# A change to a kernel

A Trainium2 kernel in raw Bass. Each change is traced through the code before it is run; then its result is given, and at the end why.

## The inputs

From the reference program:

~~~python
D_MODEL = 1024
BATCH = 1
SEQ = 1024
DEPTH = 1
N_META = 16
MIX_WIDTH = D_MODEL
ATTN_WIDTH = MIX_WIDTH // 2
POOL_WIDTH = MIX_WIDTH - ATTN_WIDTH
ATTN_HEAD_DIM = 64
ATTN_HEADS = ATTN_WIDTH // (2 * ATTN_HEAD_DIM)
ATTN_VALUE_DIM = 2 * ATTN_HEAD_DIM
POOL_WINDOWS = (2, 4, 8, 16)
POOL_GROUPS = len(POOL_WINDOWS)
POOL_GROUP_DIM = POOL_WIDTH // POOL_GROUPS
IN_WIDTH = 3 * ATTN_WIDTH + POOL_WIDTH
N_EXPERTS = 16
EXPERT_CAPACITY_FACTOR = 2
D_FF = 2048
ROPE_THETA = 10000.0
Q_BLOCK = 128
EPS = 1e-6
kernel_name = "hymba_diffattn_pool_ecmoe_block"
_drawn_inputs = setup_inputs
def setup_inputs(seed: int = 0) -> dict:
    key = jax.random.key(seed)
    ks = jax.random.split(key, 20)
    f32 = jnp.float32
    nrm = lambda k, shape, s: jax.random.normal(k, shape, f32) * s
    gain = lambda k, shape: 1.0 + 0.01 * jax.random.normal(k, shape, f32)
    return {
        "x": nrm(ks[0], (BATCH, SEQ, D_MODEL), 1.0),
        "meta_tokens": nrm(ks[1], (N_META, D_MODEL), 1.0),
        "ln1_g": gain(ks[2], (DEPTH, D_MODEL)),
        "w_in": nrm(ks[3], (DEPTH, D_MODEL, IN_WIDTH), D_MODEL ** -0.5),
        "q_norm_g": gain(ks[4], (DEPTH, ATTN_HEAD_DIM)),
        "k_norm_g": gain(ks[5], (DEPTH, ATTN_HEAD_DIM)),
        "lambda_q1": nrm(ks[6], (DEPTH, ATTN_HEAD_DIM), 0.1),
        "lambda_k1": nrm(ks[7], (DEPTH, ATTN_HEAD_DIM), 0.1),
        "lambda_q2": nrm(ks[8], (DEPTH, ATTN_HEAD_DIM), 0.1),
        "lambda_k2": nrm(ks[9], (DEPTH, ATTN_HEAD_DIM), 0.1),
        "subln_g": gain(ks[10], (DEPTH, ATTN_VALUE_DIM)),
        "pool_w": nrm(ks[11], (DEPTH, POOL_GROUPS, POOL_GROUP_DIM, POOL_GROUP_DIM), POOL_GROUP_DIM ** -0.5),
        "pool_scale": gain(ks[12], (DEPTH, POOL_WIDTH)),
        "w_out": nrm(ks[13], (DEPTH, MIX_WIDTH, D_MODEL), MIX_WIDTH ** -0.5),
        "ln2_g": gain(ks[14], (DEPTH, D_MODEL)),
        "w_router": nrm(ks[15], (DEPTH, D_MODEL, N_EXPERTS), D_MODEL ** -0.5),
        "w_gate": nrm(ks[16], (DEPTH, N_EXPERTS, D_MODEL, D_FF), D_MODEL ** -0.5),
        "w_up": nrm(ks[17], (DEPTH, N_EXPERTS, D_MODEL, D_FF), D_MODEL ** -0.5),
        "w_down": nrm(ks[18], (DEPTH, N_EXPERTS, D_FF, D_MODEL), D_FF ** -0.5),
    }
def setup_inputs(seed=0):
    import zlib
    import numpy as np
    out = dict(_drawn_inputs(seed))
    spreads = {}
    factors = {'ln1_g': 4.781,
     'q_norm_g': 8.0,
     'k_norm_g': 7.616,
     'lambda_q1': 11.607,
     'lambda_k2': 22.328,
     'subln_g': 64.0,
     'pool_scale': 21.987,
     'ln2_g': 18.195}
    for name, (base, spread) in spreads.items():
        noise = np.random.default_rng([zlib.crc32(name.encode()), seed]).standard_normal(out[name].shape)
        drawn = base * np.exp(spread * noise) if base else spread * noise
        out[name] = __import__('jax').numpy.asarray(drawn.astype(out[name].dtype))
    for name, factor in factors.items():
        out[name] = (out[name] * factor).astype(out[name].dtype)
    return out
~~~

## The kernel

This version passes the check below. Parts that the changes do not touch are left out, as marked.

~~~python
from contextlib import ExitStack
import numpy as np
import concourse.bass as bass
from concourse import mybir
F32 = mybir.dt.float32
F32R = mybir.dt.float32r
BF16 = mybir.dt.bfloat16
U32 = mybir.dt.uint32
I32 = mybir.dt.int32
ACT = mybir.ActivationFunctionType
ALU = mybir.AluOpType
AX = mybir.AxisListType
P = 128
# ... lines 14 to 16 left out
L = SEQ + META
KD = D // P
NT = -(-L // P)
HEADS = 4
DH = 64
DV = 2 * DH
GROUPS = 4
# ... lines 24 to 30 left out
SCALE = DH ** -0.5
ROWS = [min(P, L - P * t) for t in range(NT)]
CHUNK3 = [(3 * P * c, sum(ROWS[3 * c:3 * c + 3])) for c in range(NT // 3)]
OFF = (0, 348, 694)
WID = (348, 346, 346)
CHS, CHW = 346, 348
LS = 3 * CHW
KEY0 = [OFF[c] + P * j for c in range(3) for j in range(3)]
KEYS = [(P, P, WID[c] - 2 * P)[j] for c in range(3) for j in range(3)]
KPOS = [CHW * c + OFF[c] - CHS * c + P * j for c in range(3) for j in range(3)]
PADW = 8
LP = L + 2 * PADW
ROUNDS = -(-CAP // 8)
SLOT = 8 * 512
FT = FF // P
RAW, CUT = 4, 3
CG, CD = FF // 256, D // 256
CH = CG + CD
TILES = 2 * CH
SMALL = 204160
# ... lines 51 to 58 stand in the diff
def constants():
    c = np.zeros((P, C_END), np.float32)
# ... lines 61 to 67 stand in the diff
        count = np.minimum(t + w // 2, L) - np.maximum(t - w // 2, 0)
        edge = (w / count).astype(np.float32)
        c[:, C_EDGE + 16 * g:C_EDGE + 16 * g + 8] = edge[:8]
        c[:, C_EDGE + 16 * g + 8:C_EDGE + 16 * g + 16] = edge[-8:]
    half = DH // 2
    freq = np.float32(10000.0) ** (-np.arange(half, dtype=np.float32) / np.float32(half))
    ang = t.astype(np.float32)[None, :] * freq[p % half][:, None]
    c[:, C_COS:C_COS + L] = np.cos(ang)
    c[:, C_SIN:C_SIN + L] = np.sin(ang) * np.where(p % DH < half, -1.0, 1.0)[:, None]
    return c
def block_kernel(nc, x, meta_tokens, ln1_g, w_in, q_norm_g, k_norm_g, lambda_q1, lambda_k1,
# ... lines 79 to 82 left out
    parts = nc.dram_tensor("parts", [2 * HEADS, 2, P, L], F32, kind="Internal").ap()
    ctx = ExitStack()
    with ctx:
        def sem(name):
            return ctx.enter_context(nc.semaphore(name))
        base = -(-nc.sbuf_base // 64) * 64
        def at(name, offset, shape, dt=F32):
            return nc.alloc_sbuf_tensor_at(name, [P] + shape, dt, offset=base + offset)
# ... lines 91 to 93 left out
        v_hi = at("v_hi", 133248, [NT, HEADS * DV], F32R)
        v_lo = at("v_lo", 151680, [NT, HEADS * DV], F32R)
        trig_r = at("trig_r", 170112, [2 * L])
        tmp_r = at("tmp_r", 178432, [9 * CHW])
        stage = [at(f"stage{i}", 190976 + i * 2784, [2, CHW], F32R) for i in (0, 1)]
# ... lines 99 to 112 left out
        def cut(region, at, n, **how):
            part = region[:, at:at + n]
            return part.rearrange("p (a b) -> p a b", **how) if how else part
        def xt(t):
            return px_r[:, t * D:(t + 1) * D] if t < NT - 1 else x_last[:, :]
        hT = mix_r[:, :].rearrange("p (k t) -> p k t", k=KD)
        w_in_sb = [slot(s).rearrange("p (k n) -> p k n", k=KD) for s in range(4)]
        cosT, sinT = trig_r[:, 0:L], trig_r[:, L:2 * L]
# ... lines 121 to 127 stand in the diff
        mixT = hT
        w_out_sb = [w[:, :].rearrange("p (k n) -> p k n", k=KD) for w in w_out_r]
        hx = [cut(out_r, i * D, D) for i in (0, 1)]
        h2 = [cut(out_r, (2 + i) * D, D) for i in (0, 1)]
        hn = [cut(out_r, (4 + i) * D, D) for i in (0, 1)]
        hnT = [cut(out_r, (6 + i) * D, D, a=KD) for i in (0, 1)]
        g2 = out_r[:, 8 * D:9 * D]
        affT = trig_r[0:E, D:D + L]
        lgT = tmp_r[0:E, 0:NT * P]
        lg = cut(tmp_r, NT * P, NT * E, a=NT)
        mv, mif, mi = (tmp_r[0:E, at:at + 8 * ROUNDS] for at in (1500, 1700, 1900))
# ... lines 139 to 157 left out
        xg_r, xgx_r, y_r, yx_r = (next_at(n, [D]) for n in ("xg", "xgx", "y", "yx"))
        xg, xgx, y_sb, yx_sb = xg_r[:, :], xgx_r[0:CAPX, :], y_r[:, :], yx_r[0:CAPX, :]
        assert place[0] <= SMALL
        nc_rest = [SMALL]
        def sb(name, shape, dt=F32):
            here = nc_rest[0]
            nc_rest[0] += -(-int(np.prod(shape[1:])) * 4 // 32) * 32
            return nc.alloc_sbuf_tensor_at(name, shape, dt, offset=base + here)
# ... lines 166 to 172 stand in the diff
        wr = sb("wr", [P, KD, E])
        g1 = sb("g1", [P, KD])
        gq = sb("gq", [P, 2])
        sg = sb("sg", [P, 2])
        psc = sb("psc", [P, GROUPS])
        lamv = sb("lamv", [P, 4, DH])
        lamj = sb("lamj", [P, DH])
        lam = sb("lam", [P, 5])
# ... lines 181 to 196 left out
        s_cst, s_trig, s_par, s_lam, s_g2 = (sem(n) for n in ("s_cst", "s_trig", "s_par", "s_lam", "s_g2"))
        s_x = [sem(f"s_x{t}") for t in range(NT)]
        s_win = [sem(f"s_win{j}") for j in range(4)]
        s_small = sem("s_small")
        s_wout = [sem("s_wout0"), sem("s_wout1")]
        s_stage = [sem("s_stage0"), sem("s_stage1")]
        s_stk = [sem("s_stk0"), sem("s_stk1")]
        v_lo_ready = sem("v_lo_ready")
        eps_set, pad_set = sem("eps_set"), sem("pad_set")
        ssq, var_ready, std_ready, xs_ready, xtr, hT_ready = (
            sem(n) for n in ("ssq", "var_ready", "std_ready", "xs_ready", "xtr", "hT_ready"))
        proj_done, proj_taken, ms_done, sw_done, rt_ready, qk_ready, sq_ready = (
            sem(n) for n in ("proj_done", "proj_taken", "ms_done", "sw_done", "rt_ready", "qk_ready",
                             "sq_ready"))
        dve_chain, pool_chain, pads_set, win_ready, pool_d = (
            sem(n) for n in ("dve_chain", "pool_chain", "pads_set", "win_ready", "pool_d"))
# ... lines 213 to 218 stand in the diff
        osq, oms, ort, o_ready = sem("osq"), sem("oms"), sem("ort"), sem("o_ready")
        s_half, h_ready = sem("s_half"), sem("h_ready")
        s_hx, s_hp = [sem("s_hx0"), sem("s_hx1")], [sem("s_hp0"), sem("s_hp1")]
        wo_done, h2_ready, ssq2, var2, std2, hn_ready, hn_tr, hnT_ready, rout_done, lgT_ready = (
            sem(n) for n in ("wo_done", "h2_ready", "ssq2", "var2", "std2", "hn_ready", "hn_tr",
                             "hnT_ready", "rout_done", "lgT_ready"))
        s_sums, s_table = [sem("s_sums0"), sem("s_sums1")], [sem("s_table0"), sem("s_table1")]
        lg_tr, lg_sub, lg_exp, aff_ready, aff_tr, ids_ready, ids_tr, route_ready = (
            sem(n) for n in ("lg_tr", "lg_sub", "lg_exp", "aff_ready", "aff_tr", "ids_ready",
                             "ids_tr", "route_ready"))
        s_w = [[sem(f"s_w{i}{h}") for h in (0, 1)] for i in range(RAW)]
        gidx_set, s_gath, s_gathx, xg_tr, xh_ready, xl_ready = (
            sem(n) for n in ("gidx_set", "s_gath", "s_gathx", "xg_tr", "xh_ready", "xl_ready"))
        hi_ready, lo_ready, tile_done, part_ready, gu_ready, silu_ready, ahi_ready = (
            sem(n) for n in ("hi_ready", "lo_ready", "tile_done", "part_ready", "gu_ready", "silu_ready",
                             "ahi_ready"))
        a_pool, a_mul, a_dve, ypart_ready, y_ready, y_tr, y_taken, gcur_set = (
            sem(n) for n in ("a_pool", "a_mul", "a_dve", "ypart_ready", "y_ready", "y_tr", "y_taken", "gcur_set"))
        sidx_set, s_scat, s_scatx, s_out = (sem(n) for n in ("sidx_set", "s_scat", "s_scatx", "s_out"))
        STEPS = HEADS * NT
        TURNS = STEPS + 3
        TRIOS = STEPS // 3
        half_turns = {s: n for n, s in enumerate([s for s in range(3, TURNS) if s % 3 < 2][:2 * NT])}
        b7_use = {}
        for s in range(TURNS):
            if s in half_turns:
                b7_use["half", half_turns[s]] = len(b7_use)
# ... lines 246 to 256 stand in the diff
            sp.dma_start(cst[:], consts[:, 0:C_COS]).then_inc(s_cst, 16)
            for t in range(NT):
                if t == 0:
                    sp.dma_start(xt(0)[0:META, :], meta_tokens).then_inc(s_x[0], 16)
                    sp.dma_start(xt(0)[META:P, :], x[0, 0:P - META, :]).then_inc(s_x[0], 16)
                else:
                    a = P * t - META
                    sp.dma_start(xt(t)[0:ROWS[t], :], x[0, a:a + ROWS[t], :]).then_inc(s_x[t], 16)
            with nc.allow_non_contiguous_dma(reason="small parameters"):
                sp.dma_start(g1[:], ln1_g.rearrange("o (k p) -> p (o k)", p=P)).then_inc(s_par, 16)
                for m in range(2):
                    at = slice(DH * m, DH * m + DH)
# ... lines 269 to 272 left out
            for j in (2, 3, 0, 1):
                sp.dma_start(w_in_sb[j], w_in[0].rearrange("(k p) n -> p k n", p=P)[:, :, 512 * j:512 * j + 512]
                             ).then_inc(s_win[j], 16)
                if j == 2:
                    sp.dma_start(trig_r[:], consts[:, C_COS:C_END]).then_inc(s_trig, 16)
# ... lines 278 to 286 left out
            for i in range(6 * HEADS):
                n, c = i // 3, i % 3
                sp.wait_ge(qk_ready, i + 1)
                sp.dma_start(parts[n, :, :, OFF[c]:OFF[c] + WID[c]].rearrange("a p t -> p a t"),
                             stage[i % 2][:, :, 0:WID[c]].bitcast(F32)).then_inc(s_stage[i % 2], 16)
            sp.wait_ge(proj_done, ITEMS)
            load_w_out(0)
            sp.wait_ge(pool_done, 3 * GROUPS)
# ... lines 295 to 359 left out
        def _(pool):
            steps = [0]
            def link(ins):
                steps[0] += 1
                ins.then_inc(pool_chain, 1)
                pool.wait_ge(pool_chain, steps[0])
            pool.memset(eps[:], EPS).then_inc(eps_set, 1)
            pool.wait_ge(xtr, NT)
            for g in range(GROUPS):
# ... lines 369 to 376 stand in the diff
                    reach = 2 ** g - 2 ** lv if lv else 2 ** g - 1
                    lo, hi = PADW - reach, PADW + L + reach
# ... lines 379 to 390 stand in the diff
                    pool.wait_ge(s_stage[i], 16 * 3 * (h + 1))
                for half in range(2):
                    at = slice(DH * half, DH * half + DH)
                    for m in range(2):
                        pool.dma_start(stk[h % 2][at, m, 0:2, :],
# ... lines 396 to 402 stand in the diff
            load_heads(2)
            pool.wait_ge(scores, 4 * NT)
            load_heads(3)
            def gather(e):
                pool.tensor_copy(gidx[:, 0:1], idx[:, 0, bass.ds(e, 1)]).then_inc(gidx_set, 1)
                pool.tensor_copy(gidx[0:CAPX, 1:2], idx[0:CAPX, 1, bass.ds(e, 1)]).then_inc(gidx_set, 1)
                pool.wait_ge(gidx_set, 2)
                pool.indirect_dma_start(xg, None, table, bass.IndirectOffsetOnAxis(ap=gidx[:, 0:1], axis=0)
# ... lines 411 to 414 left out
            def scatter(e, first):
# ... lines 416 to 422 left out
                pool.indirect_dma_start(sums, bass.IndirectOffsetOnAxis(ap=sidx[:, 0:1], axis=0), y_sb, None,
                                        compute_op=ALU.add).then_inc(s_scat, 16)
                pool.indirect_dma_start(sums, bass.IndirectOffsetOnAxis(ap=sidx[0:CAPX, 1:2], axis=0), yx_sb, None,
                                        compute_op=ALU.add).then_inc(s_scatx, 16)
                pool.sem_clear(sidx_set)
            for t in range(NT):
# ... lines 429 to 431 left out
                pool.tensor_tensor(hx[b][0:R, :], hx[b][0:R, :], hp_r[b][0:R, :], ALU.add).then_inc(h_ready, 1)
# ... lines 433 to 435 left out
            def hidden(e, c, first=False):
# ... lines 437 to 440 left out
                pool.tensor_tensor(act_f[c % 2][:], silu[c % 2][:], up, ALU.mult).then_inc(a_pool, 1)
                pool.tensor_tensor(a_bf[:, 2 * c:2 * c + 2, :], silu[c % 2][:], up, ALU.mult).then_inc(a_pool, 1)
                pool.wait_ge(ahi_ready, CG * e + c + 1)
                pool.tensor_tensor(a_hl[:, 2 * c:2 * c + 2, CAP:2 * CAP], act_f[c % 2][:],
                                   a_hl[:, 2 * c:2 * c + 2, 0:CAP].bitcast(F32), ALU.subtract).then_inc(a_pool, 1)
# ... lines 446 to 467 left out
        def _(act):
# ... lines 469 to 481 left out
            def rope_root(i):
                act.wait_ge(ms_done, i + 1)
                if i >= 2:
                    act.wait_ge(qk_ready, i - 1)
                W = WID[i % 3]
                act.activation(rt[i % 2][:, 0:W], PS[:, 4 + i % 2, 0:W], ACT.Sqrt, bias=eps[:, 0:1]).then_inc(rt_ready, 1)
            act.wait_ge(s_par, 16 * 7)
            for t in range(NT):
                act.wait_ge(proj_done, t + 1)
                act.activation(v_hi[0:KEYS[t], t, :], PS[0:KEYS[t], t % 4, :], ACT.Copy).then_inc(proj_taken, 1)
            for n in range(3 * GROUPS):
                i, g, c = G0 + n, n // 3, n % 3
                act.wait_ge(proj_done, i + 1)
                act.activation(pbuf[:, g, PADW + OFF[c]:PADW + OFF[c] + WID[c]], PS[:, i % 4, 0:WID[c]], ACT.Copy
                               ).then_inc(proj_taken, 1)
            for i in range(6 * HEADS):
                n, W, bank = i // 3, WID[i % 3], (Q0 + i) % 4
                act.wait_ge(proj_done, Q0 + i + 1)
                if i >= 2:
                    act.wait_ge(ms_done, i - 1)
                act.activation(sq[i % 2][:, 0:W], PS[:, bank, 0:W], ACT.Square).then_inc(sq_ready, 1)
                if i >= 3:
                    act.wait_ge(qk_ready, i - 2)
                    act.wait_ge(sw_done, 4 * (i - 2))
                act.activation(qg[i % 3][:, 0:W], PS[:, bank, 0:W], ACT.Identity, scale=gq[:, n % 2:n % 2 + 1]
                               ).then_inc(proj_taken, 1)
                if i:
                    rope_root(i - 1)
                if i >= 2:
                    act.wait_ge(qk_ready, i - 1)
                act.wait_ge(proj_taken, Q0 + i + 1)
                half = DH // 2
                for b in range(P // half):
                    src, dst = slice(half * b, half * b + half), slice(half * (b ^ 1), half * (b ^ 1) + half)
                    act.activation(qs_r[i % 2][dst, 0:W], qg[i % 3][src, 0:W], ACT.Copy).then_inc(sw_done, 1)
# ... lines 517 to 519 left out
            def exps(s, m):
# ... lines 521 to 527 left out
                act.activation(p[0:R, :].rearrange("p (c t) -> p c t", c=3), PS[0:R, 3 * m:3 * m + 3, 0:CHW], ACT.Exp,
# ... lines 529 to 535 left out
            def take_hi(s, b):
                R, col = ROWS[s % NT], (s % 3) * P
                act.wait_ge(tr_done, 3 * s + b + 1)
                if s % 3 == 0 and s:
                    act.wait_ge(pv_third, s - 3 + b + 1)
                act.activation(aT_hi[:, 3 * b:3 * b + 3, col:col + R],
                               PS[:, 6, 0:3 * P].rearrange("p (n r) -> p n r", n=3)[:, :, 0:R], ACT.Copy).then_inc(tr_hi, 1)
            def take_pv(j):
                h, at = j // 3, 3 * P * (j % 3)
                N = sum(ROWS[3 * (j % 3):3 * (j % 3) + 3])
                act.wait_ge(pv_third, 3 * j + 3)
                act.activation(mixT[:, h, at:at + N], PS[:, 7, 0:N], ACT.Copy).then_inc(b7_taken, 1)
            def take_pool(n):
                g, c = n // 3, n % 3
                act.wait_ge(pool_done, n + 1)
                act.activation(mixT[:, HEADS + g, OFF[c]:OFF[c] + WID[c]], PS[:, n % 4, 0:WID[c]], ACT.Identity,
# ... lines 552 to 558 left out
            for n in range(3 * GROUPS):
                take_pool(n)
            def square_o(j):
                at, W = CHUNK3[j // HEADS]
                if j >= 2:
                    act.wait_ge(oms, j - 1)
                act.activation(o_sq[j % 2][:, 0:W], mixT[:, j % HEADS, at:at + W], ACT.Square).then_inc(osq, 1)
            def root_o(j):
                W = CHUNK3[j // HEADS][1]
                act.wait_ge(oms, j + 1)
                if j >= 2:
                    act.wait_ge(o_ready, j - 1)
                act.activation(o_rt[j % 2][:, 0:W], PS[:, o_bank(j), 0:W], ACT.Sqrt, bias=eps[:, 0:1]).then_inc(ort, 1)
            for i in (0, 1):
                act.wait_ge(s_stage[i], 16 * 3 * HEADS)
            for s in range(TURNS):
                turn = 0 <= s - 2 < STEPS
                if turn:
                    take_hi(s - 2, 0)
                if s < STEPS:
                    exps(s, 0)
                if turn:
                    take_hi(s - 2, 1)
                if 0 <= s - 1 < STEPS:
                    scale_map1(s - 1)
                if s < STEPS:
# ... lines 585 to 599 stand in the diff
                act.wait_ge(hn_tr, t + 1)
                if t >= 2:
                    act.wait_ge(rout_done, t - 1)
                act.activation(hnT[t % 2][:, :, 0:R], two_banks(4).rearrange("p (k r) -> p k r", k=KD)[:, :, 0:R],
                               ACT.Copy).then_inc(hnT_ready, 1)
            def take_logits(t):
                R = ROWS[t]
                act.wait_ge(rout_done, t + 1)
# ... lines 608 to 616 stand in the diff
                if t >= 2:
                    act.wait_ge(s_table[b], 16 * (t // 2))
                    act.wait_ge(hn_tr, t - 1)
                act.activation(hn[b][0:R, :], h2[b][0:R, :], ACT.Square, accum_out=st2[0:R, 0, t:t + 1]).then_inc(ssq2, 1)
                act.wait_ge(var2, t + 1)
                act.activation(st2[0:R, 2, t:t + 1], st2[0:R, 1, t:t + 1], ACT.Sqrt).then_inc(std2, 1)
                if t:
                    take_logits(t - 1)
# ... lines 625 to 710 left out
        def _(dve):
            steps = [0]
            def count(ins):
                steps[0] += 1
                ins.then_inc(dve_chain, 1)
                return steps[0]
            def link(ins):
                dve.wait_ge(dve_chain, count(ins))
            def scale_rows(t):
                R = ROWS[t]
                dve.wait_ge(std_ready, t + 1)
                link(dve.reciprocal(st[0:R, 3, t:t + 1], st[0:R, 2, t:t + 1]))
                dve.tensor_scalar(xt(t)[0:R, :], xt(t)[0:R, :], st[0:R, 3, t:t + 1], None, ALU.mult).then_inc(xs_ready, 1)
            def take_xt(t):
                R = ROWS[t]
                dve.wait_ge(xtr, t + 1)
                for b in range(2):
                    gain = g1[:, 4 * b:4 * b + 4].unsqueeze(2).broadcast_to([P, 4, R])
                    dve.tensor_tensor(hT[:, 4 * b:4 * b + 4, P * t:P * t + R],
                                      PS[:, 2 * (t % 2) + b, :].rearrange("p (k r) -> p k r", k=4)[:, :, 0:R],
                                      gain, ALU.mult).then_inc(hT_ready, 1)
            for t in range(NT + 2):
                if t < NT:
                    R = ROWS[t]
                    dve.wait_ge(ssq, t + 1)
                    dve.tensor_scalar(st[0:R, 1, t:t + 1], st[0:R, 0, t:t + 1], 1.0 / D, EPS, ALU.mult, ALU.add
# ... lines 737 to 743 left out
            for t in range(NT):
                R = KEYS[t]
                dve.wait_ge(proj_taken, t + 1)
                dve.tensor_tensor(v_lo[0:R, t, :], PS[0:R, t % 4, :], v_hi[0:R, t, :].bitcast(F32), ALU.subtract
                                  ).then_inc(v_lo_ready, 1)
            dve.wait_ge(s_lam, 64)
            for m in range(2):
                ins = dve.tensor_tensor_reduce(lamj[:], lamv[:, 2 * m, :], lamv[:, 2 * m + 1, :], 1.0, 0.0,
                                               ALU.mult, ALU.add, lam[:, m:m + 1])
                ins.then_inc(lam_dot, 1)
                dve.wait_ge(lam_dot, m + 1)
            dve.tensor_scalar(sg[:, 1:2], sg[:, 0:1], 1.0 - LAM_INIT, None, ALU.mult)
            def pool_diff(g):
                w = WINDOWS[g]
                s = lev[(sum(range(g + 2)) - 1) % 2]
                dve.wait_ge(win_ready, g + 1)
                for a, b in ((PADW, 0), (PADW + L - 8, 8)):
                    link(dve.tensor_tensor(s[:, a:a + 8], s[:, a:a + 8], edge[:, g, b:b + 8], ALU.mult))
                dve.scalar_tensor_tensor(out=pbuf[:, g, PADW:PADW + L], in0=s[:, PADW:PADW + L], scalar=1.0 / w,
                                         in1=pbuf[:, g, PADW:PADW + L], op0=ALU.mult, op1=ALU.subtract
                                         ).then_inc(pool_d, 1)
            dve.wait_ge(s_trig, 16)
# ... lines 766 to 783 stand in the diff
            link(dve.tensor_tensor(lam[:, 4:5], lam[:, 2:3], lam[:, 3:4], ALU.subtract))
            link(dve.tensor_scalar(lam[:, 4:5], lam[:, 4:5], LAM_INIT, None, ALU.add))
            def row_max(s, m):
                R = ROWS[s % NT]
                dve.wait_ge(scores, 2 * s + m + 1)
                return count(dve.tensor_reduce(mx[0:R, s % 2, m:m + 1], PS[0:R, 3 * m:3 * m + 3, 0:CHW], AX.XY, ALU.max))
            def exp_bias(s, m, max_done):
                R, b = ROWS[s % NT], s % 2
                dve.wait_ge(dve_chain, max_done)
                dve.tensor_scalar(nb[0:R, b, m:m + 1], mx[0:R, b, m:m + 1], -SCALE, None, ALU.mult).then_inc(nb_ready, 1)
            def twice_counted(s):
                R, b = ROWS[s % NT], s % 2
                dve.wait_ge(exp_done, 2 * s + 2)
                for m, p in enumerate((probs_a[s % 3], probs_b[b])):
                    twice = p[0:R, :].rearrange("p (c t) -> p c t", c=3)[:, 1:3, 0:2]
                    done = count(dve.tensor_reduce(zs[0:R, b, 1, m:m + 1], twice, AX.XY, ALU.add))
                return done
            def row_sums(s, twice_done):
                R, b = ROWS[s % NT], s % 2
                dve.wait_ge(dve_chain, twice_done)
                link(dve.tensor_tensor(zs[0:R, b, 2, :], zs[0:R, b, 0, :], zs[0:R, b, 1, :], ALU.subtract))
                return count(dve.reciprocal(zs[0:R, b, 3, :], zs[0:R, b, 2, :]))
            def map1_factor(s, recip_done):
                R, b = ROWS[s % NT], s % 2
                dve.wait_ge(dve_chain, recip_done)
                dve.tensor_tensor(rl[0:R, b:b + 1], zs[0:R, b, 3, 1:2], lam[0:R, 4:5], ALU.mult).then_inc(rl_ready, 1)
            def difference(s):
                R, b = ROWS[s % NT], s % 2
                dve.wait_ge(map1_ready, s + 1)
                dve.scalar_tensor_tensor(out=probs_a[s % 3][0:R, :], in0=probs_a[s % 3][0:R, :],
                                         scalar=zs[0:R, b, 3, 0:1], in1=probs_b[b][0:R, :],
                                         op0=ALU.mult, op1=ALU.subtract).then_inc(diff_ready, 1)
            def take_lo(s, b):
                R, col = ROWS[s % NT], (s % 3) * P
                dve.wait_ge(tr_hi, 3 * s + b + 1)
                dve.tensor_tensor(aT_lo[:, 3 * b:3 * b + 3, col:col + R],
                                  PS[:, 6, 0:3 * P].rearrange("p (n r) -> p n r", n=3)[:, :, 0:R],
                                  aT_hi[:, 3 * b:3 * b + 3, col:col + R].bitcast(F32), ALU.subtract).then_inc(tr_lo, 1)
            def scale_o(j):
                at, W = CHUNK3[j // HEADS]
                o = mixT[:, j % HEADS, at:at + W]
                dve.wait_ge(ort, j + 1)
                link(dve.reciprocal(o_rt[j % 2][:, 0:W], o_rt[j % 2][:, 0:W]))
                dve.scalar_tensor_tensor(out=o, in0=o, scalar=sg[:, 1:2], in1=o_rt[j % 2][:, 0:W],
                                         op0=ALU.mult, op1=ALU.mult).then_inc(o_ready, 1)
            for s in range(TURNS):
                new, last, turn = s < STEPS, 0 <= s - 1 < STEPS, 0 <= s - 2 < STEPS
# ... lines 831 to 838 left out
                if turn:
                    take_lo(s - 2, 0)
                if last:
                    map1_factor(s - 1, recip_done)
                if new:
                    exp_bias(s, 1, row_max(s, 1))
                if turn:
                    take_lo(s - 2, 1)
                if last:
# ... lines 848 to 861 stand in the diff
                    dve.wait_ge(s_sums[b], 16 * (t // 2))
                dve.tensor_tensor(h2[b][0:R, :], two_banks(2 * b, R), hx[b][0:R, :], ALU.add).then_inc(h2_ready, 1)
                dve.wait_ge(ssq2, t + 1)
                dve.tensor_scalar(st2[0:R, 1, t:t + 1], st2[0:R, 0, t:t + 1], 1.0 / D, EPS, ALU.mult, ALU.add
                                  ).then_inc(var2, 1)
                dve.wait_ge(std2, t + 1)
                link(dve.reciprocal(st2[0:R, 3, t:t + 1], st2[0:R, 2, t:t + 1]))
                dve.scalar_tensor_tensor(out=hn[b][0:R, :], in0=h2[b][0:R, :], scalar=st2[0:R, 3, t:t + 1],
                                         in1=g2[0:R, :], op0=ALU.mult, op1=ALU.mult).then_inc(hn_ready, 1)
            dve.wait_ge(lg_tr, 1)
            lp = PS[:, 7, 0:NT * E].rearrange("p (t e) -> p t e", t=NT)
            link(dve.tensor_reduce(sm[:, 0, :], lp, AX.X, ALU.max))
            dve.tensor_tensor(lg, lp, sm[:, 0, :].unsqueeze(2).broadcast_to([P, NT, E]), ALU.subtract).then_inc(lg_sub, 1)
            dve.wait_ge(lg_exp, 1)
            link(dve.tensor_reduce(sm[:, 1, :], lg, AX.X, ALU.add))
            link(dve.reciprocal(sm[:, 2, :], sm[:, 1, :]))
            dve.tensor_tensor(lg, lg, sm[:, 2, :].unsqueeze(2).broadcast_to([P, NT, E]), ALU.mult).then_inc(aff_ready, 1)
            dve.wait_ge(aff_tr, 1)
            link(dve.tensor_copy(affT, PS[0:E, 0:3, :].rearrange("p b n -> p (b n)")[:, 0:L]))
            for r in range(ROUNDS):
                best = mv[:, 8 * r:8 * r + 8]
                link(dve.max(best, affT))
                link(dve.max_index(mi[:, 8 * r:8 * r + 8], best, affT))
                if r < ROUNDS - 1:
                    link(dve.match_replace(affT, best, affT, -1.0))
            dve.tensor_copy(mif, mi).then_inc(ids_ready, 1)
            dve.wait_ge(ids_tr, 1)
            for n, (dst, rows) in enumerate(((idx[:, 0, :], P), (gat[:, 0, :], P), (idx[0:CAPX, 1, :], CAPX),
                                             (gat[0:CAPX, 1, :], CAPX))):
                dve.tensor_copy(dst, PS[0:rows, 4, n * E:(n + 1) * E]).then_inc(route_ready, 1)
            def cut_lo(e, c, h):
                cols = slice(2048 * h, 2048 * h + 2048)
                dve.wait_ge(hi_ready, TILES * e + 2 * c + h + 1)
                dve.tensor_tensor(w_lo[c % CUT][:, cols], raw[c % RAW][:, cols], w_hi[c % CUT][:, cols].bitcast(F32),
                                  ALU.subtract).then_inc(lo_ready, 1)
            def sum_gu(e, n, first=False):
# ... lines 898 to 905 left out
                dve.tensor_tensor(gu[c % 2][:, n % 2, :, :], PS[:, 2 * (n % 2):2 * (n % 2) + 2, 0:CAP], low_sum[n % 2][:],
                                  ALU.add).then_inc(gu_ready, 1)
            def last_hidden(e):
# ... lines 909 to 912 left out
                dve.tensor_tensor(act_f[c % 2][:], silu[c % 2][:], up, ALU.mult).then_inc(a_mul, 1)
                dve.tensor_tensor(a_bf[:, 2 * c:2 * c + 2, :], silu[c % 2][:], up, ALU.mult)
                dve.wait_ge(ahi_ready, CG * e + c + 1)
                dve.tensor_tensor(a_hl[:, 2 * c:2 * c + 2, CAP:2 * CAP], act_f[c % 2][:],
                                  a_hl[:, 2 * c:2 * c + 2, 0:CAP].bitcast(F32), ALU.subtract).then_inc(a_dve, 1)
            def sum_y(e, t, first=False):
# ... lines 919 to 921 left out
                dve.tensor_tensor(yT[:, t, :], PS[:, 4 + t % 2, 0:CAP], ypart[t % 2][:], ALU.add).then_inc(y_ready, 1)
            def take_x(e, b):
                n = min(3, KD - 3 * b)
                ks = slice(3 * b, 3 * b + n)
                src = PS[:, 6 + b % 2, 0:n * CAP].rearrange("p (k c) -> p k c", k=n)
                dve.wait_ge(xh_ready, 3 * e + b + 1)
                dve.tensor_tensor(x_hl[:, ks, CAP:2 * CAP], src, x_hl[:, ks, 0:CAP].bitcast(F32), ALU.subtract
# ... lines 929 to 965 left out
        def _(pe):
# ... lines 967 to 976 left out
            def stats(i):
                W = WID[i % 3]
# ... lines 979 to 981 left out
                pe.matmul(PS[:, 4 + i % 2, 0:W], blk_mean, sq[i % 2][:, 0:W], start=True, stop=True).then_inc(ms_done, 1)
            def bank_free(i):
                if i >= 4:
                    pe.wait_ge(proj_taken, i - 3)
# ... lines 986 to 997 left out
            pe.wait_ge(pads_set, 2 * GROUPS)
            for n in range(3 * GROUPS):
                i, g, c = G0 + n, n // 3, n % 3
                bank_free(i)
                for k in range(KD):
                    ins = pe.matmul(PS[:, i % 4, 0:WID[c]], w_in_sb[3][:, k, P * g:P * g + P],
                                    hT[:, k, OFF[c]:OFF[c] + WID[c]], start=k == 0, stop=k == KD - 1)
                ins.then_inc(proj_done, 1)
            for i in range(6 * HEADS):
# ... lines 1007 to 1009 left out
                bank_free(Q0 + i)
                for k in range(KD):
                    ins = pe.matmul(PS[:, (Q0 + i) % 4, 0:WID[c]], w_in_sb[n % 2][:, k, P * (n // 2):P * (n // 2) + P],
                                    hT[:, k, OFF[c]:OFF[c] + WID[c]], start=k == 0, stop=k == KD - 1)
# ... lines 1014 to 1016 left out
            stats(6 * HEADS - 1)
            def score(s, m):
# ... lines 1019 to 1024 left out
                for c in range(3):
                    for n in range(2):
                        ins = pe.matmul(PS[0:R, 3 * m + c, 0:CHW], stk[b][:, m, n, P * q:P * q + R],
                                        stk[b][:, m, 2, CHS * c:CHS * c + CHW], start=n == 0, stop=n == 1)
# ... lines 1029 to 1054 left out
            def pool_product(n):
# ... lines 1056 to 1059 left out
                pe.matmul(PS[:, n % 4, 0:WID[c]], poolw[:, g, :], pbuf[:, g, PADW + OFF[c]:PADW + OFF[c] + WID[c]],
                          start=True, stop=True).then_inc(pool_done, 1)
            def half_product(n, ks):
                t, half = n // 2, n % 2
                if ks[0] == HEADS:
                    bank7_free(("half", n))
                    if n < 2:
                        pe.wait_ge(s_wout[half], 16)
                for k in ks:
                    ins = pe.matmul(PS[0:ROWS[t], 7, :], mixT[:, k, P * t:P * t + ROWS[t]], w_out_sb[half][:, k, :],
                                    start=k == HEADS, stop=k == KD - 1)
                if ks[-1] == KD - 1:
                    ins.then_inc(half_done, 1)
# ... lines 1073 to 1079 stand in the diff
            pe.wait_ge(proj_taken, ITEMS)
            for n in range(3 * GROUPS):
                pool_product(n)
            pe.wait_ge(qk_ready, 6 * HEADS)
            pe.wait_ge(pool_taken, 3 * GROUPS)
            score(0, 0)
            score(0, 1)
            for s in range(TURNS):
                turn = 0 <= s - 2 < STEPS
                if turn:
# ... lines 1090 to 1094 left out
                if turn:
# ... lines 1096 to 1100 left out
                if turn:
                    transposes(s - 2, 2)
                if s + 1 < STEPS:
                    score(s + 1, 0)
                    score(s + 1, 1)
                if s % 3 == 1 and s >= 4:
                    pv((s - 4) // 3, 0)
                for j in early_subln.get(s, ()):
# ... lines 1109 to 1114 stand in the diff
                pe.wait_ge(hn_ready, t + 1)
                if t:
                    pe.wait_ge(hnT_ready, t)
                for k in range(KD):
                    ins = pe.transpose(PS[:, 4 + k // 4, (k % 4) * P:(k % 4) * P + R],
                                       hn[t % 2][0:R, k * P:(k + 1) * P], ident[0:R, 0:R])
                ins.then_inc(hn_tr, 1)
            def router(t):
                R = ROWS[t]
                pe.wait_ge(hnT_ready, t + 1)
                if t:
                    pe.wait_ge(lgT_ready, t)
                for k in range(KD):
                    ins = pe.matmul(PS[0:E, 6, 0:R], wr[:, k, :], hnT[t % 2][:, k, 0:R], start=k == 0, stop=k == KD - 1)
                ins.then_inc(rout_done, 1)
# ... lines 1130 to 1135 stand in the diff
                    for k in range(HEADS):
                        ins = pe.matmul(PS[0:R, 2 * (t % 2) + half, :], mixT[:, k, P * t:P * t + R],
                                        w_out_sb[half][:, k, :], start=k == 0, stop=k == HEADS - 1)
                    if half == 0 and t:
                        hn_transposes(t - 1)
# ... lines 1141 to 1148 stand in the diff
            pe.wait_ge(pad_set, 1)
            for t in range(NT):
                ins = pe.transpose(PS[:, 7, t * E:(t + 1) * E], lgT[:, P * t:P * t + P], ident[0:E, 0:E])
            ins.then_inc(lg_tr, 1)
            pe.wait_ge(h2_ready, NT)
            pe.wait_ge(aff_ready, 1)
            for t in range(NT):
                ins = pe.transpose(PS[0:E, t // 4, (t % 4) * P:(t % 4) * P + P], lg[:, t, :], ident)
# ... lines 1157 to 1175 left out
            def gate_up(e, n, early=False):
# ... lines 1177 to 1183 left out
                for h in range(2):
                    bank = 2 * f + h
                    hi, lo = (w[c % CUT][:, 2048 * h:2048 * h + 2048].rearrange("p (k n) -> p k n", k=KD)
                              for w in (w_hi, w_lo))
                    for k in range(KD):
                        pe.matmul(PS[:, bank, 0:2 * CAP], hi[:, k, f * P:(f + 1) * P], x_hl[:, k, :],
                                  start=k == 0, stop=False, skip_group_check=True)
                    for k in range(KD):
                        ins = pe.matmul(PS[:, bank, 0:CAP], lo[:, k, f * P:(f + 1) * P], x_bf[:, k, :],
                                        start=False, stop=k == KD - 1, skip_group_check=True)
                ins.then_inc(tile_done, 1)
            def down(e, t, ks, early=False):
# ... lines 1196 to 1205 left out
                hi, lo = (w[c % CUT][:, :].rearrange("p (k n) -> p k n", k=FT) for w in (w_hi, w_lo))
                for k in ks:
                    pe.matmul(PS[:, 4 + t % 2, 0:2 * CAP], hi[:, k, f0:f0 + P], a_hl[:, k, :],
                              start=k == 0, stop=False, skip_group_check=True)
                for k in ks:
                    ins = pe.matmul(PS[:, 4 + t % 2, 0:CAP], lo[:, k, f0:f0 + P], a_bf[:, k, :],
# ... lines 1212 to 1266 left out
~~~

## The check

Each version is built for the chip and then run in the instruction-level simulator with its race detector on. The run must end, and the outputs must be finite and agree with the reference within bounds. A version can fail by a data race, a semaphore race, a deadlock, NaN or inf, wrong values, a read of memory that it has not written, or a refusal by the build. The simulator fills memory that was never written with NaN and refuses most reads of bytes that still belong to an earlier tile. The race detector takes semaphore waits and drains, with what follows from them, as order. Queue order serves between TensorE's matmuls and transposes, except in the row-tile case below; on another engine it does not order a compute instruction's write after an earlier compute instruction's read, whatever the distance. It also counts as data races, when nothing orders them, two engines on one PSUM bank and 32-partition quadrant, reads included; two matmuls from different row tiles of one tiling mode into one bank and quadrant; and two Pool instructions in which different Q7 cores both read or both write the same 16 partitions, the cores being counted from each operand's start partition. A wait on an engine's compute instruction covers its earlier compute instructions. Most reads of SBUF or PSUM bytes last written under another tensor's name are refused, padding included.

## Change 1, to the kernel above

~~~diff
--- before.py
+++ after.py
@@ -51,8 +51,8 @@
 G0 = NT
 Q0 = G0 + 3 * GROUPS
 ITEMS = Q0 + 6 * HEADS
-C_ID, C_BLK, C_SWAP, C_ONE = 0, P, 2 * P, 3 * P
-C_EDGE = 4 * P
+C_ID, C_BLK, C_ONE = 0, P, 2 * P
+C_EDGE = 3 * P
 C_COS = C_EDGE + GROUPS * 16
 C_SIN = C_COS + L
 C_END = C_SIN + L
@@ -61,7 +61,6 @@
     p = np.arange(P)
     c[p, C_ID + p] = 1.0
     c[:, C_BLK:C_BLK + P] = (p[:, None] // DH == p[None, :] // DH) / DH
-    c[p, C_SWAP + (p ^ (DH // 2))] = 1.0
     c[:, C_ONE:C_ONE + P] = 1.0 / DV
     t = np.arange(L)
     for g, w in enumerate(WINDOWS):
@@ -121,7 +120,9 @@
         sq = [tmp_r[:, i * CHW:(i + 1) * CHW] for i in (0, 1)]
         qg = [tmp_r[:, i * CHW:(i + 1) * CHW] for i in (2, 3, 4)]
         rt = [tmp_r[:, i * CHW:(i + 1) * CHW] for i in (5, 6)]
-        ta, tb = (tmp_r[:, i * CHW:(i + 1) * CHW] for i in (7, 8))
+        ta = [tmp_r[:, 7 * CHW:8 * CHW], at("ta1", 200576, [CHW])[:, :]]
+        tb = tmp_r[:, 8 * CHW:9 * CHW]
+        whole = at("whole", 201984, [CHW])
         qs_r = [at(f"qs{i}", off, [CHW]) for i, off in ((0, 197760), (1, 199168))]
         pbuf = cut(px_r, 0, GROUPS * LP, a=GROUPS)
         lev = [px_r[:, (GROUPS + i) * LP:(GROUPS + i + 1) * LP] for i in (0, 1)]
@@ -166,7 +167,6 @@
         cst = sb("cst", [P, C_COS])
         ident = cst[:, C_ID:C_ID + P]
         blk_mean = cst[:, C_BLK:C_BLK + P]
-        swap = cst[:, C_SWAP:C_SWAP + P]
         dv_mean = cst[:, C_ONE:C_ONE + P]
         edge = cst[:, C_EDGE:C_COS].rearrange("p (g c) -> p g c", g=GROUPS)
         poolw = sb("poolw", [P, GROUPS, P])
@@ -213,6 +213,7 @@
         lam_dot, lam_exp, lam_ready = sem("lam_dot"), sem("lam_exp"), sem("lam_ready")
         scores, nb_ready, exp_done, diff_ready, tr_done, tr_hi, tr_lo = (
             sem(n) for n in ("scores", "nb_ready", "exp_done", "diff_ready", "tr_done", "tr_hi", "tr_lo"))
+        cos_ready, hi_staged = sem("cos_ready"), sem("hi_staged")
         rl_ready, map1_ready = sem("rl_ready"), sem("map1_ready")
         pv_third, pool_done, pool_taken, half_done, b7_taken = (
             sem(n) for n in ("pv_third", "pool_done", "pool_taken", "half_done", "b7_taken"))
@@ -246,11 +247,10 @@
             if s % 3 == 1 and s >= 4:
                 b7_use["pv", (s - 4) // 3] = len(b7_use)
         assert len(b7_use) == TRIOS + 2 * NT
-        early_subln = {STEPS: (0, 1), STEPS + 1: (2,), STEPS + 2: (3,)}
+        early_subln = {STEPS: (0, 1), STEPS + 1: (2, 3), STEPS + 2: (4, 5)}
+        LATE = 7
         def o_bank(j):
-            return j if j < HEADS else 7
-        subln_turns = {t: range(2 * HEADS - 4 + 2 * (t - 1), 2 * HEADS - 4 + 2 * (t - 1) + 2) for t in (1, 2, 3, 4)}
-        assert [j for t in subln_turns for j in subln_turns[t]] == list(range(HEADS, 3 * HEADS))
+            return j % 6 if j < LATE else 7
         block = ctx.enter_context(nc.Block())
         @block.sync
         def _(sp):
@@ -369,8 +369,7 @@
                 pool.memset(pbuf[:, g, 0:PADW], 0.0).then_inc(pads_set, 1)
                 pool.memset(pbuf[:, g, PADW + L:LP], 0.0).then_inc(pads_set, 1)
             pool.wait_ge(pads_set, 2 * GROUPS)
-            n = 0
-            for g in range(GROUPS):
+            def windows(g):
                 pool.wait_ge(proj_taken, G0 + 3 * (g + 1))
                 src = pbuf[:, g, :]
                 for lv in range(g + 1):
@@ -379,12 +378,11 @@
                     a, b = (1, 0) if lv == 0 else (2 ** (lv - 1), 2 ** (lv - 1))
                     if lv == 0 and g:
                         pool.wait_ge(pool_d, g)
-                    dst = lev[n % 2]
+                    dst = lev[(g * (g + 1) // 2 + lv) % 2]
                     ins = pool.tensor_tensor(dst[:, lo:hi], src[:, lo - a:hi - a], src[:, lo + b:hi + b], ALU.add)
                     if lv < g:
                         link(ins)
                     src = dst
-                    n += 1
                 ins.then_inc(win_ready, 1)
             def load_heads(h):
                 for i in (0, 1):
@@ -396,7 +394,29 @@
                                      parts[2 * h, :, DH * m:DH * m + DH, :].rearrange("a p t -> p a t")).then_inc(s_stk[h % 2], 16)
                     pool.dma_start(stk[h % 2][at, :, 2, :],
                                  parts[2 * h + 1, half].rearrange("(m p) t -> p m t", m=2)).then_inc(s_stk[h % 2], 16)
-            load_heads(0)
+            def cosines(i):
+                W, at = WID[i % 3], slice(OFF[i % 3], OFF[i % 3] + WID[i % 3])
+                pool.wait_ge(proj_taken, Q0 + i + 1)
+                if i >= 2:
+                    pool.wait_ge(qk_ready, i - 1)
+                pool.tensor_tensor(ta[i % 2][:, 0:W], qg[i % 3][:, 0:W], cosT[:, at], ALU.mult).then_inc(cos_ready, 1)
+            windows(0)
+            pool.wait_ge(s_trig, 16)
+            cosines(0)
+            for i in range(6 * HEADS):
+                W = WID[i % 3]
+                if i + 1 < 6 * HEADS:
+                    cosines(i + 1)
+                pool.wait_ge(hi_staged, i + 1)
+                if i:
+                    pool.wait_ge(qk_ready, i)
+                link(pool.tensor_tensor(whole[:, 0:W], ta[i % 2][:, 0:W], rt[i % 2][:, 0:W], ALU.mult))
+                pool.tensor_tensor(stage[i % 2][:, 1, 0:W], whole[:, 0:W], stage[i % 2][:, 0, 0:W].bitcast(F32),
+                                   ALU.subtract).then_inc(qk_ready, 1)
+                if i % 5 == 4 and i // 5 + 1 < GROUPS:
+                    windows(i // 5 + 1)
+                if i == 9:
+                    load_heads(0)
             pool.wait_ge(proj_done, ITEMS)
             load_heads(1)
             pool.wait_ge(scores, 2 * NT)
@@ -585,15 +605,20 @@
                     exps(s, 1)
                 if s in half_turns:
                     take_half(half_turns[s])
+                if turn:
+                    take_hi(s - 2, 2)
+                if s % 3 == 2 and s >= 5:
+                    take_pv((s - 5) // 3)
+                for j in early_subln.get(s - 1, ()):
+                    root_o(j)
                 for j in early_subln.get(s, ()):
                     if j == 0:
                         act.wait_ge(b7_taken, b7_use["pv", 3 * (HEADS - 1)] + 1)
                     square_o(j)
-                    root_o(j)
-                if turn:
-                    take_hi(s - 2, 2)
-                if s % 3 == 2 and s >= 5:
-                    take_pv((s - 5) // 3)
+            for j in early_subln[STEPS + 2]:
+                root_o(j)
+            square_o(LATE - 1)
+            root_o(LATE - 1)
             act.wait_ge(b7_taken, len(b7_use))
             def take_hn(t):
                 R = ROWS[t]
@@ -608,9 +633,10 @@
                 act.activation(lgT[:, P * t:P * t + R], PS[0:E, 6, 0:R], ACT.Copy).then_inc(lgT_ready, 1)
             for t in range(NT):
                 R, b = ROWS[t], t % 2
-                for j in subln_turns.get(t, ()):
-                    square_o(j)
-                    root_o(j)
+                if LATE + t < 3 * HEADS:
+                    square_o(LATE + t)
+                if t and LATE + t - 1 < 3 * HEADS:
+                    root_o(LATE + t - 1)
                 if t:
                     take_hn(t - 1)
                 act.wait_ge(h2_ready, t + 1)
@@ -766,18 +792,18 @@
             for i in range(6 * HEADS):
                 W = WID[i % 3]
                 at = slice(OFF[i % 3], OFF[i % 3] + W)
-                hi, lo = (stage[i % 2][:, n, 0:W] for n in (0, 1))
+                dve.wait_ge(sw_done, 4 * i + 4)
+                dve.wait_ge(cos_ready, i + 1)
+                if i:
+                    dve.wait_ge(hi_staged, i)
+                link(dve.tensor_tensor(tb[:, 0:W], qs_r[i % 2][:, 0:W], sinT[:, at], ALU.mult))
                 dve.wait_ge(rt_ready, i + 1)
+                count(dve.tensor_tensor(ta[i % 2][:, 0:W], ta[i % 2][:, 0:W], tb[:, 0:W], ALU.add))
                 link(dve.reciprocal(rt[i % 2][:, 0:W], rt[i % 2][:, 0:W]))
-                dve.tensor_tensor(ta[:, 0:W], qg[i % 3][:, 0:W], cosT[:, at], ALU.mult)
-                dve.wait_ge(sw_done, 4 * i + 4)
-                link(dve.tensor_tensor(tb[:, 0:W], qs_r[i % 2][:, 0:W], sinT[:, at], ALU.mult))
-                link(dve.tensor_tensor(ta[:, 0:W], ta[:, 0:W], tb[:, 0:W], ALU.add))
                 if i >= 2:
                     dve.wait_ge(s_stage[i % 2], 16 * (i // 2))
-                link(dve.tensor_tensor(hi, ta[:, 0:W], rt[i % 2][:, 0:W], ALU.mult))
-                link(dve.tensor_tensor(tb[:, 0:W], ta[:, 0:W], rt[i % 2][:, 0:W], ALU.mult))
-                dve.tensor_tensor(lo, tb[:, 0:W], hi.bitcast(F32), ALU.subtract).then_inc(qk_ready, 1)
+                dve.tensor_tensor(stage[i % 2][:, 0, 0:W], ta[i % 2][:, 0:W], rt[i % 2][:, 0:W], ALU.mult
+                                  ).then_inc(hi_staged, 1)
                 if i % 5 == 4 and i // 5 < GROUPS:
                     pool_diff(i // 5)
             dve.wait_ge(lam_exp, 1)
@@ -848,14 +874,16 @@
                     difference(s - 1)
                 if turn:
                     take_lo(s - 2, 2)
-                for j in early_subln.get(s, ()):
+                for j in early_subln.get(s - 1, ()):
                     scale_o(j)
+            for j in (*early_subln[STEPS + 2], LATE - 1):
+                scale_o(j)
             dve.memset(lgT[:, L:NT * P], 0.0).then_inc(pad_set, 1)
             dve.wait_ge(s_g2, 16)
             for t in range(NT):
                 R, b = ROWS[t], t % 2
-                for j in subln_turns.get(t, ()):
-                    scale_o(j)
+                if t and LATE + t - 1 < 3 * HEADS:
+                    scale_o(LATE + t - 1)
                 dve.wait_ge(wo_done, t + 1)
                 dve.wait_ge(h_ready, t + 1)
                 if t >= 2:
@@ -1073,7 +1101,7 @@
             def mean_o(j):
                 W = CHUNK3[j // HEADS][1]
                 pe.wait_ge(osq, j + 1)
-                if j > HEADS:
+                if j == 6 or j > LATE:
                     pe.wait_ge(ort, j)
                 pe.matmul(PS[:, o_bank(j), 0:W], dv_mean, o_sq[j % 2][:, 0:W], start=True, stop=True).then_inc(oms, 1)
             pe.wait_ge(s_small, 32)
@@ -1109,6 +1137,7 @@
                     if j == 0:
                         pe.wait_ge(exp_done, 2 * STEPS)
                     mean_o(j)
+            mean_o(LATE - 1)
             pe.wait_ge(b7_taken, len(b7_use))
             def hn_transposes(t):
                 R = ROWS[t]
@@ -1130,6 +1159,8 @@
             for t in range(NT):
                 R = ROWS[t]
                 pe.wait_ge(o_ready, HEADS * (t // 3 + 1))
+                if t == 0:
+                    pe.wait_ge(ort, LATE)
                 if t >= 2:
                     pe.wait_ge(h2_ready, t - 1)
                 for half in range(2):
@@ -1141,8 +1172,8 @@
                 ins.then_inc(wo_done, 1)
                 if t:
                     router(t - 1)
-                for j in subln_turns.get(t + 1, ()):
-                    mean_o(j)
+                if LATE + t < 3 * HEADS:
+                    mean_o(LATE + t)
             hn_transposes(NT - 1)
             router(NT - 1)
             pe.wait_ge(lgT_ready, NT)
~~~

### Trace

1. The diff, hunk by hunk.
- Constants: the swap block leaves; C_EDGE becomes 3P, and cst shrinks by 512 bytes per partition.
- Buffers: `ta` becomes two (tmp_r slot 7, and `ta1` at 200576); `whole` at 201984; tb stays one.
- Semaphores: cos_ready and hi_staged are new.
- early_subln takes j=0..5, LATE=7, and `o_bank` is j%6 below 7, else bank 7.
- Pool: `windows(g)` becomes a function; cosines, the second product and the lo subtraction move here, with qk_ready. load_heads(0) moves to i==9.
- ACT and DVE: root_o and scale_o run one turn after square_o; the late ones follow t.
- DVE rope: reordered, ends at hi_staged.
- PE: mean_o waits, mean_o(6), the `ort` wait at t==0, late means.

2. Constants and space. The trig DMA copies `consts[:, C_COS:C_END]`, 2L columns, whatever C_COS is. cst is P by C_COS and its id, block, one and edge slices fall within it. ta1 holds 348*4 = 1392 bytes, 200576 to 201968; whole runs 201984 to 203376. qs1 ends at 199168+1392 = 200560, and SMALL is 204160. Neither touches a printed rope buffer. Lines 99 to 112 may place other regions there; they are left out.

3. Are ta, qg and cosT written before Pool reads them? `cosines(i)` waits proj_taken Q0+i+1, which ACT raises on the qg copy of item i; `pool.wait_ge(s_trig, 16)` precedes cosines(0). Pool's tensor_tensor touches SBUF only, all from partition 0, so each core keeps its own partitions. `whole` is written before its read, joined by `link`.

4. Reuse of ta. cosines(0) writes slot 0, cosines(1) slot 1. cosines(2), issued in Pool's trip 1, waits qk_ready 1: Pool's lo of item 0 is complete, so its earlier read of ta[0] is too. DVE's in-place add on item 0 precedes hi_staged 1, which Pool awaited. In trip 22, cosines(23) waits qk_ready 22, already produced. The two slots close.

5. DVE rope trip. Trip 0 waits sw_done 4 and cos_ready 1, multiplies into tb and links; then rt_ready 1, the counted add, and the linked reciprocal. The wait on the reciprocal covers the earlier add, so the hi product reads settled ta and rt. In trip i, `hi_staged >= i` precedes the tb write and covers the previous add's read. qs and rt: ACT rewrites either after qk_ready i-1, thus after item i-2 left both DVE and Pool. qg slot i%3: ACT waits qk_ready i-2, so cosines(i-3) is complete.

6. stage and `whole`. DVE waits s_stage[i%2] at 16*(i//2) before hi; Pool waits hi_staged i+1 before lo, so the lo half inherits that DMA completion. At i=2 the value is 16, the finish of DMA 0. SP issues DMA i only at qk_ready i+1, after both halves. One DMA per stage semaphore is in flight, which meets the Trainium skill's DMA warning against counts filled by a later transfer. `whole` in trip i waits qk_ready i, so the previous lo has read it.

7. Can the loop stop? Pool trip i first needs qg of item i+1. ACT there needs qk_ready i-1 and ms_done i; Pool has already raised qk_ready to i. ACT then runs rope_root(i), releasing DVE i, whose cos_ready i+1 came a trip earlier. windows(1) follows Pool trip 4 and waits pool_d 1; DVE raises it after its trip 4, since win_ready 1 came before the loop. Trips 9 and 14 serve windows 2 and 3 by pool_d 2 and 3; pool_diff(3) at trip 19 finds win_ready 4. DVE trip 5 needs cos_ready 6, issued in Pool trip 4 ahead of windows(1). No cycle. The lev index is 0; 1,2; 3,4,5; 6..9, as the old n gave.

8. Is load_heads(0) too early at i==9? It waits s_stage 48 on both slots: DMAs 0..5, all of head 0. DVE's items 6 and 7 had already required those values. The V and pooling projections have finished by then through proj_taken. What stk[0] shares bytes with is in left-out lines; no printed access conflicts.

9. After the rope, ACT waits s_stage 96/2... the printed value is 16*3*HEADS = 192 on each slot, so "96/2" is wrong: 192 means all twelve DMAs per slot, and each follows Pool's qk_ready. Attention writes over rope buffers by ACT are therefore behind Pool's reads as well.

10. Early sublayer norm; STEPS=36, TURNS=39. ACT turn 36: square 0,1. Turn 37: root 0,1, square 2 (oms 1) and 3 (oms 2). Turn 38: take_pv(11), root 2,3, square 4,5. After: root 4,5, square 6, root 6. PE means follow squares at the same turns, with mean_o(6) after. DVE scales 0,1 at 37, 2,3 at 38, then 4,5,6. root_o(4) needs o_ready 3, from scale_o(2) at turn 38; root_o(6) needs o_ready 5, from scale_o(4). Every need points backwards. PE turn 37's transposes precede mean_o(2), so ACT's take_hi is not starved.

11. PSUM banks. Means 0..5 use banks 0..5 after exp_done 72; exps on either map followed row_max through nb_ready, so all score reads are over. mean_o(6) reuses bank 0 behind ort 6. Is the output projection at t=0 clear of ACT's reads? `pe.wait_ge(ort, LATE)` needs root_o(6), hence all roots in banks 0..5, covering banks 2,3 at t=1 and 4,5 for hn_transposes. mean_o(7) takes bank 7 after b7_taken is full; mean_o(8) waits ort 8.

12. mixT data. Job 6 is head 2, chunk 1, trio 7, before trio 9, whose completion ACT awaited at j=0. Jobs 7..11 follow the full b7_taken wait, trios 10 and 11 included.

13. Late jobs. t=0: square 7, mean 7. t=1: square 8 (oms 7), root 7 (oms 8, o_ready 6), scale 7; PE's mean 8 waits ort 8, which root 7 gives without needing mean 8. t=5: root 11, scale 11. PE's o_ready 8 at t=3 needs scale 7 of t=1; o_ready 12 at t=6 needs scale 11 of t=5, before DVE's wait on wo_done 6, which PE has given at t=5. It ends. o_sq slot 0 for job 8 waits mean 6; o_rt slot 1 for job 7 waits scale 5.

14. Weighing. No printed access is left open. The riskiest new one is Pool's read of rt and ta beside ACT's and DVE's rewrites; qk_ready raised by Pool's lo, with hi_staged before it, closes that. Residual risk lies in the unseen layout of ta1, whole and stk. The forecast is a pass.

Verdict before the run: it passes the check (chance of passing: 82 in 100).

### Result

The version passed the check.

## Why change 1 passed

A near version deadlocked:

~~~text
DeadlockException: Deadlock detected!
simulate(): machine quiescent with 8 timeline(s) still parked — deadlock:
  Core 0: PL waits for DVE, DVE waits for PL.
  The program has branches, so an instruction said to be still to come may never run.
  Core 0: PL is stuck at I-497 (TensorTensor, kernel.py:383): pool_d (Sem145) is 0 and must be >= 1. DVE I-3282 (TensorScalarPtr, kernel.py:787) would add 1, but comes 34 instructions after I-3227, where DVE is stuck; 3 more instructions would add to it.
[cut]
~~~

From that version to this one:

~~~diff
--- before.py
+++ after.py
@@ -370,6 +370,5 @@
                 pool.memset(pbuf[:, g, PADW + L:LP], 0.0).then_inc(pads_set, 1)
             pool.wait_ge(pads_set, 2 * GROUPS)
-            n = 0
-            for g in range(GROUPS):
+            def windows(g):
                 pool.wait_ge(proj_taken, G0 + 3 * (g + 1))
                 src = pbuf[:, g, :]
@@ -380,10 +379,9 @@
                     if lv == 0 and g:
                         pool.wait_ge(pool_d, g)
-                    dst = lev[n % 2]
+                    dst = lev[(g * (g + 1) // 2 + lv) % 2]
                     ins = pool.tensor_tensor(dst[:, lo:hi], src[:, lo - a:hi - a], src[:, lo + b:hi + b], ALU.add)
                     if lv < g:
                         link(ins)
                     src = dst
-                    n += 1
                 ins.then_inc(win_ready, 1)
             def load_heads(h):
@@ -403,4 +401,5 @@
                     pool.wait_ge(qk_ready, i - 1)
                 pool.tensor_tensor(ta[i % 2][:, 0:W], qg[i % 3][:, 0:W], cosT[:, at], ALU.mult).then_inc(cos_ready, 1)
+            windows(0)
             pool.wait_ge(s_trig, 16)
             cosines(0)
@@ -415,4 +414,6 @@
                 pool.tensor_tensor(stage[i % 2][:, 1, 0:W], whole[:, 0:W], stage[i % 2][:, 0, 0:W].bitcast(F32),
                                    ALU.subtract).then_inc(qk_ready, 1)
+                if i % 5 == 4 and i // 5 + 1 < GROUPS:
+                    windows(i // 5 + 1)
                 if i == 9:
                     load_heads(0)
~~~

The new dependency most easily broken is a cycle between Pool and DVE. DVE's trip 0 now needs `dve.wait_ge(cos_ready, i + 1)`, while windows 1 to 3 on Pool need `pool.wait_ge(pool_d, g)`, and `pool_diff(0)` runs only after DVE trip 4.

The near version ran all four windows in one loop before `cosines(0)`. At g=1 Pool waited for `pool_d` 1, so no cosine was issued. The message shows this: PL stuck at I-497 with `pool_d` 0, and DVE I-3282, which would add 1, 34 instructions after the stuck I-3227. That I-3227 is the first `cos_ready` wait is likely; the message does not name its semaphore. "3 more instructions" fits `pool_diff(1)` to `pool_diff(3)`.

Here `windows(0)`, which has no `pool_d` wait, comes first, and `if i % 5 == 4 and i // 5 + 1 < GROUPS:` places windows 1, 2 and 3 after Pool trips 4, 9 and 14. DVE can then reach `pool_diff(0)`, (1) and (2). The original kernel also ran the windows up front, but its DVE made the cosine product itself and needed from Pool in the rope loop only the `win_ready` that `pool_diff` awaits. The rule comes from the code: each queue is in order, so a wait must not stand ahead of the work its producer needs.

On a chip. No chip run of this version is shown, and a pass in the simulator leaves that open.

The trace in hindsight. The forecast was right. Step 7 decided it: "windows(1) follows Pool trip 4 and waits pool_d 1", with `cos_ready` 6 already issued in that trip, is exactly the order that avoids the cycle the near version hit. Recounted: `pool_diff` for g=0..3 follows DVE trips 4, 9, 14, 19; the lev indices are 0, then 1,2, then 3 to 5, then 6 to 9; `s_stage` ends at 192 per slot, twelve DMAs each. 

Step 14 ranks the ta and rt rewrites first, though the near version failed at step 7's place. Steps 2 and 8 leave the layout of ta1, whole and stk to left-out lines, and step 11 leans on a partly unprinted `exps`; the pass settles these for the simulator.

To carry over. When work moves to another engine so that two engines now feed each other, walk both queues in order and check that no wait on the second engine's late result stands before the work that engine needs to get there.
